# A change to a kernel

A Trainium2 kernel in raw Bass. Each change is traced through the code before it is run; then its result is given, and at the end why.

## The inputs

From the reference program:

~~~python
D_MODEL = 1024
BATCH = 1
SEQ = 256
DEPTH = 2
N_EVEN = (DEPTH + 1) // 2
N_ODD = DEPTH // 2
NORM_EPS = 1e-6
HEAD_DIM = 64
ROPE_DIM = HEAD_DIM // 4
ROPE_THETA = 500000.0
MASK_NEG = -1e30
RWKV_HEADS = 8
RWKV_WIDTH = RWKV_HEADS * HEAD_DIM
RWKV_DECAY_RANK = 32
RWKV_A_RANK = 32
RWKV_GATE_RANK = 96
RWKV_GN_EPS = 64e-5
RWKV_COLS = 3 * RWKV_WIDTH + RWKV_DECAY_RANK + RWKV_A_RANK + RWKV_GATE_RANK
RWKV_SPLITS = [RWKV_WIDTH, 2 * RWKV_WIDTH, 3 * RWKV_WIDTH, 3 * RWKV_WIDTH + RWKV_DECAY_RANK, 3 * RWKV_WIDTH + RWKV_DECAY_RANK + RWKV_A_RANK]
NSA_Q_HEADS = 8
NSA_KV_HEADS = 2
NSA_GROUP = NSA_Q_HEADS // NSA_KV_HEADS
NSA_WIDTH = NSA_Q_HEADS * HEAD_DIM
NSA_KV_WIDTH = NSA_KV_HEADS * HEAD_DIM
NSA_COLS = NSA_WIDTH + 6 * NSA_KV_WIDTH + 3 * NSA_Q_HEADS
NSA_SPLITS = [NSA_WIDTH + i * NSA_KV_WIDTH for i in range(7)]
CMP_BLOCK = 32
CMP_STRIDE = 16
CMP_HIDDEN = 2 * HEAD_DIM
SLC_BLOCK = 64
SLC_TOPN = 16
SLC_Q_CHUNK = 64
WINDOW = 512
WIN_BLOCK = 128
~~~

The reference program's inputs, by name, type and shape:

~~~text
x: float32 [1, 256, 1024]
norm_mix: float32 [2, 1024]
norm_ffn: float32 [2, 1024]
norm_final: float32 [1024]
hyb_w_in: float32 [1, 1024, 3000]
hyb_w_out: float32 [1, 1024, 1024]
rwkv_mu: float32 [1, 1696]
rwkv_w0: float32 [1, 512]
rwkv_w_up: float32 [1, 32, 512]
rwkv_a0: float32 [1, 512]
rwkv_a_up: float32 [1, 32, 512]
rwkv_g_up: float32 [1, 96, 512]
rwkv_k_k: float32 [1, 512]
rwkv_k_a: float32 [1, 512]
rwkv_r_k: float32 [1, 8, 64]
rwkv_gn_w: float32 [1, 512]
rwkv_gn_b: float32 [1, 512]
nsa_pe_k: float32 [1, 32, 64]
nsa_w1_k: float32 [1, 2048, 128]
nsa_b1_k: float32 [1, 128]
nsa_w2_k: float32 [1, 128, 64]
nsa_pe_v: float32 [1, 32, 64]
nsa_w1_v: float32 [1, 2048, 128]
nsa_b1_v: float32 [1, 128]
nsa_w2_v: float32 [1, 128, 64]
ssm_w_in: float32 [1, 1024, 5152]
ssm_conv_w: float32 [1, 4, 3072]
ssm_conv_b: float32 [1, 3072]
ssm_dt_bias: float32 [1, 32]
ssm_a_log: float32 [1, 32]
ssm_d: float32 [1, 32]
ssm_norm_w: float32 [1, 2048]
ssm_w_out: float32 [1, 2048, 1024]
moe_wg: float32 [2, 1024, 4]
moe_bg: float32 [2, 4]
moe_we: float32 [2, 1024, 32]
moe_be: float32 [2, 32]
moe_w_gate: float32 [2, 32, 1024, 512]
moe_w_up: float32 [2, 32, 1024, 512]
moe_w_down: float32 [2, 32, 512, 1024]
~~~

## The kernel

This version passes the check below. Parts that the changes do not touch are left out, as marked.

~~~python
import math
import numpy as np
import concourse.bass as bass
from concourse import mybir
from contextlib import ExitStack
F32 = mybir.dt.float32
F32R = mybir.dt.float32r
U32 = mybir.dt.uint32
I32 = mybir.dt.int32
ALU = mybir.AluOpType
ACT = mybir.ActivationFunctionType
AX = mybir.AxisListType
P = 128
D = 1024
SEQ = 256
HALVES = SEQ // P
KD = D // P
BANK = 512
NEG = -1e30
HEADS, HD = 8, 64
RW = HEADS * HD
# ... lines 22 to 28 left out
ROPE_HALF = 8
# ... lines 30 to 50 left out
    at, out = 0, {}
# ... lines 52 to 58 left out
CONST, NCONST = columns([("ident", 128), ("before", 128), ("upto", 128), ("ones", 128),
# ... lines 60 to 64 left out
FEAT, NFEAT = columns([("mu", 12), ("mu_wa", 1), ("mu_g", 1), ("w0", 4), ("a0", 4), ("k_k", 4),
# ... lines 66 to 68 left out
ROWS, NROWS = columns([("mix0", D), ("ffn0", D), ("mix1", D), ("ffn1", D), ("final", D), ("gn_w", RW),
                       ("gn_b", RW), ("dt_bias", MH), ("a_log", MH)])
def shape_tables():
    c = np.zeros((P, NCONST), np.float32)
    def put(name, v):
        at, n = CONST[name]
        c[:, at:at + n] = v.reshape(P, n)
    i = np.arange(P)
    put("ident", np.eye(P))
# ... lines 78 to 110 left out
class Count:
    def __init__(self, key, new):
        self.key, self.n, self.new = key, 0, new
    def one(self, mark=None):
        self.n += 1
        if mark is not None:
            assert mark not in self.new, mark
            self.new[mark] = (self.key, self.n)
        return 1
def build(nc, a, known, new):
    ctx = ExitStack()
    sem = lambda name: ctx.enter_context(nc.semaphore(name))
    pe_done, act_done, dve_done, pool_done = sem("pe_done"), sem("act_done"), sem("dve_done"), sem("pool_done")
    sems = {"pe": pe_done, "act": act_done, "dve": dve_done, "pool": pool_done}
    E = {k: Count(k, new) for k in sems}
    PE, AC, DV, PO = E["pe"], E["act"], E["dve"], E["pool"]
    def at(*mark):
        who, n = known.get(mark, ("pe", 1))
        return sems[who], n
    def sb(stack, name, shape, dt=F32):
        return stack.enter_context(nc.sbuf_tensor(name, shape, dt))
    bank = [ctx.enter_context(nc.psum_tensor(f"bank{i}", [P, BANK], F32)) for i in range(8)]
    h = sb(ctx, "h", [P, HALVES, D])
    cst = sb(ctx, "cst", [P, NCONST])
    feat = sb(ctx, "feat", [P, NFEAT])
    eps_n = sb(ctx, "eps_n", [P, 4])
    def C(name, rows=P):
        o, n = CONST[name]
        return cst[0:rows, o:o + n]
    def FT(name, rows=P):
        o, n = FEAT[name]
        return feat[0:rows, o:o + n]
    def row_src(name):
        o, n = ROWS[name]
        return a["rows"][0:1, o:o + n].to_broadcast([P, n])
    turn = {"n": {}, "at": {}, "last": [None] * 8}
    def take(pe, *job, pool=tuple(range(8))):
        n = turn["n"].get(pool, 0)
        turn["n"][pool] = n + 1
        b = pool[n % len(pool)]
        if turn["last"][b] is not None:
            pe.wait_ge(*at("read", *turn["last"][b]))
        turn["last"][b] = job
        new[("bank",) + job] = ("pe", b)
        return bank[b]
    def bank_of(*job):
        return bank[known.get(("bank",) + job, ("pe", 0))[1]]
    def rep(ap, n, axis=1):
        ap = ap.unsqueeze(axis)
        shape = list(ap.shape)
        shape[axis] = n
        return ap.to_broadcast(shape)
    warm = sb(ctx, "warm", [P, 16])
    warmed = [0]
    diag = sb(ctx, "diag", [P, HALVES, P])
    gain = sb(ctx, "gain", [P, D])
    rw = sb(ctx, "rw", [P, KD, LW])
    NORMS = ("mix0", "ffn0", "mix1", "ffn1", "final")
    def warm_table(act, func):
# ... lines 170 to 178 stand in the diff
            nc.scalar.activation(std[:, t:t + 1], ss[:, t:t + 1], ACT.Sqrt, scale=1.0 / D, bias=eps_n[:, 0:1]).then_inc(
                act_done, AC.one(("std", tag, t)))
# ... lines 181 to 187 stand in the diff
            nc.vector.reciprocal(rstd[:, t:t + 1], std[:, t:t + 1]).then_inc(dve_done, DV.one())
            dve.wait_ge(dve_done, DV.n)
            if turns:
                nc.vector.tensor_scalar(diag[:, t, :], C("ident"), rstd[:, t:t + 1], None, ALU.mult).then_inc(
                    dve_done, DV.one(("u", tag, t)))
            else:
                nc.vector.tensor_scalar(hg[:, t, :], hg[:, t, :], rstd[:, t:t + 1], None, ALU.mult).then_inc(
                    dve_done, DV.one(("u", tag, t)))
    def turn_pe(pe, tag, hg, tiles, pool=tuple(range(8))):
        for t in range(HALVES):
            pe.wait_ge(*at("u", tag, t))
            for q in range(tiles // 4):
                b = take(pe, "turn", tag, t, q, pool=pool)
                for k in range(4):
                    i = nc.tensor.matmul(b[:, k * P:(k + 1) * P], hg[:, t, (4 * q + k) * P:(4 * q + k + 1) * P],
                                         diag[:, t, :], start=True, stop=True)
                i.then_inc(pe_done, PE.one(("turn", tag, t, q)))
    def turn_act(act, tag, dst, tiles):
        for t in range(HALVES):
            for q in range(tiles // 4):
                act.wait_ge(*at("turn", tag, t, q))
                nc.scalar.copy(dst[:, 4 * q:4 * q + 4, t * P:(t + 1) * P],
                               bank_of("turn", tag, t, q)[:, :].rearrange("p (k t) -> p k t", k=4)).then_inc(
                    act_done, AC.one(("read", "turn", tag, t, q)))
    s_ld = {n: sem("ld_" + n) for n in ("x", "small", "gain", "w0", "w1", "w2", "par", "nsaw", "wj", "out", "rw", "ident")}
    loads = {n: 0 for n in s_ld}
    def got(name):
        return s_ld[name], loads[name]
    def load(eng, name, dst, src):
        loads[name] += 16
        eng.dma_start(dst, src).then_inc(s_ld[name], 16)
    def load_gain(sp, tag):
        n = NORMS.index(tag)
        if n:
            sp.wait_ge(*at("hg", NORMS[n - 1], 1))
        load(sp, "gain", gain[:, :], row_src(tag))
    def load_router(sp, layer):
        load(sp, "rw", rw[:, :, :], a["router"][layer].rearrange("(k p) n -> p k n", p=P))
    class Area:
        def __init__(self, at):
            self.at = at
        def __call__(self, name, shape, dt=F32):
            lo = self.at
            self.at = lo + 32 * (-(-4 * math.prod(shape[1:]) // 32))
            assert self.at <= AREA_END, name
            return nc.alloc_sbuf_tensor_at(name, shape, dt, offset=lo)
        def slots(self):
            return (self.at - AREA) // SLOT_BYTES
    AREA, AREA_END, SLOT_BYTES = 32 * (-(-nc.sbuf_base // 32)), nc.sbuf_usable_end, 4 * DC
    ring_area = Area(AREA)
    raw = ring_area("raw", [P, NSLOT, DC])
    hg_, uT_ = (Area(AREA + (NSLOT - 2 + i) * SLOT_BYTES) for i in range(2))
    hg_, uT_ = hg_("hg", [P, HALVES, D]), uT_("uT", [P, KD, SEQ])
    junk_ = Area(AREA + (NSLOT - 1) * SLOT_BYTES)("junk", [P, D])
    moe = Area(ring_area.at)
    ux = moe("ux", [P, HALVES, KD, P])
    comb, rank, hit, later = (moe(n, [P, HALVES, EXPERTS]) for n in ("comb", "rank", "hit", "later"))
    tiles_f, tiles_i = moe("tf", [P, 1]), moe("ti", [P, 1], I32)
    key = moe("key", [P, EXPERTS // 8, EXPERTS])
    count, caps = moe("count", [P, EXPERTS]), moe("caps", [P, EXPERTS])
    over = moe("over", [P, 4])
    high = moe("high", [P, 8])
    ranked, seq = moe("ranked", [P, EXPERTS], U32), moe("seq", [P, EXPERTS], I32)
    ss_, std_, rstd_ = (moe(n, [P, HALVES]) for n in ("ss", "std", "rstd"))
    lgT = moe("lgT", [P, SEQ])
# ... lines 253 to 268 left out
    raw_main = [sem(f"m_raw{c}") for c in range(NSLOT)]
    raw_over = [[sem(f"o{layer}_raw{c}") for c in range(OVER_RING * CHUNKS)] for layer in range(2)]
# ... lines 271 to 279 left out
    def load_ahead(sp, layer, first, last):
        for n in range(first, last):
# ... lines 282 to 310 left out
    par = hyb("par", [P, 4 * RW])
# ... lines 312 to 316 left out
    w2 = hyb("w2", [P, 2, HD])
# ... lines 318 to 353 left out
    wr = hyb("wr", [P, 2, KD, BANK])
    flat = lambda ap, *dims: ap.rearrange("p " + " ".join(dims) + " -> p (" + " ".join(dims) + ")")
    u = front[:, 0:2 * D].rearrange("p (t d) -> p t d", t=HALVES)
    junk = front[:, 3 * D:4 * D]
    w1 = front[:, :].rearrange("p (l m) -> p l m", m=P)
# ... lines 359 to 363 left out
    ring_ = flat(wr[:, :, :, :], "g", "k", "n")
    akr, xr_, wu = (ring_[:, 2 * D * i:2 * D * (i + 1)].rearrange("p (n x s) -> p n x s", n=SL, x=2) for i in range(3))
    lv = ring_[:, 6 * D:8 * D].rearrange("p (b n s) -> p b n s", b=2, n=SL)
    nrb = flat(z[:, :, :], "c", "t")[:, 0:3 * D].rearrange("p (n x s) -> p n x s", n=SL, x=3)
    qkf = flat(qk[:, :, :, :], "t", "n", "d")
    bh, kh = (qkf[:, D * i:D * (i + 1)].rearrange("p (c t) -> p c t", c=4) for i in range(2))
    kk2, rk = exc, dcy
    slots64 = lambda x: flat(x[:, :, :], "c", "t").rearrange("p (n s) -> p n s", n=SL)
    tri, triT, prod = slots64(amt), slots64(kk), slots64(kp)
    qt = cum[:, :, :].rearrange("p j (c s) -> p j c s", c=4)
    mt = exc[:, 0:2, :].rearrange("p j (c s) -> p j c s", c=4)
    gs = exc[:, 2:4, :].rearrange("p j (c s) -> p j c s", c=4)
    S = dd[:, :, :].rearrange("p j (c s) -> p j c s", c=4)
    gsq = prod.rearrange("p (t n) i -> p t n i", t=HALVES)
    r4, k4, v4 = zz[:, 0:4, :], zz[:, 4:8, :], zz[:, 8:12, :]
    g_up = par[0:G_RANK, RW:2 * RW]
    gn_w, gn_b = par[:, 2 * RW:3 * RW], par[:, 3 * RW:4 * RW]
    rp = pr[:, 0, :, :].rearrange("p n (t a) -> p n t a", t=HALVES)
    pcT = flat(mixr[0:NCMP, :, :], "t", "d").rearrange("p (n s) -> p n s", s=P)
    srcn, srcr = kh, dcy
    wo_n = [zz[:, 4 * i:4 * i + 4, :] for i in range(3)] + [bh]
    wo_n = [flat(x, "c", "t") for x in wo_n]
    wo_r = [flat(lv[:, 0], "n", "s"), flat(lv[:, 1], "n", "s"), flat(amt[:, :, :], "c", "t"),
            flat(xr_, "n", "x", "s")[:, 0:D]]
    DECAY = -math.exp(-0.5)
    SCALE = HD ** -0.5
    GRP = [(0, 512), (512, 512), (1024, 440), (1464, 512), (1976, 512), (2488, 512)]
    VG = 4 * HD + 24
    LO = [(VG, W_RANK + A_RANK), (VG + W_RANK + A_RANK, G_RANK)]
    NR, NK, NV = 0, 1, 2
    UNITS = [(t, br, g) for t in range(HALVES) for br in range(2) for g in range(KV)]
    LAST = LEVELS[-1]
    w_hyb = a["hyb_w_in"][0].rearrange("(k p) n -> p k n", p=P)
    wv_hyb = a["hyb_w_out"][0].rearrange("(k p) n -> p k n", p=P)
    slot = lambda t, e, c: t * HEADS + e * 4 + c
    at64 = lambda q: slice(CHK * q, CHK * q + CHK)
    head = lambda e, c: slice((2 * c + e) * HD, (2 * c + e + 1) * HD)
    chunk = lambda t, q: slice(t * P + CHK * q, t * P + CHK * (q + 1))
    tok = lambda t: slice(t * P, (t + 1) * P)
# ... lines 403 to 415 stand in the diff
            load(sp, "par", gn_w, row_src("gn_w"))
            load(sp, "par", gn_b, row_src("gn_b"))
            for x, n in enumerate("kv"):
                load(sp, "nsaw", w2[:, x, :], a["nsa_w2_" + n][0])
                load(sp, "nsaw", pe_[HD * x:HD * x + HD, :], a["pe_" + n])
            load_router(sp, 0)
            load_gain(sp, "ffn0")
            sp.wait_ge(*at("turn", "mix0", 1, 1))
            for x, n in enumerate("kv"):
                load(sp, "nsaw", w1[HD * x:HD * x + HD, :, :], a["nsa_w1_" + n][0].rearrange("(l d) m -> d l m", d=HD))
            for g in range(2, 6):
                sp.wait_ge(*at("group", g - 2))
                load(sp, f"w{g % 2}", wr[:, g % 2, :, 0:GRP[g][1]], w_hyb[:, :, GRP[g][0]:GRP[g][0] + GRP[g][1]])
            sp.wait_ge(*at("vt", 1))
            sp.wait_ge(*at("bt", 1))
            load(sp, "w2", zz[:, :, :].rearrange("p (k c) t -> p k (c t)", k=3), wv_hyb[:, 4:7, :])
            load(sp, "w2", wo_n[3], wv_hyb[:, 7, :])
            sp.wait_ge(*at("wu", 1, 1))
            for k in range(4):
                load(sp, "wj", wo_r[k], wv_hyb[:, k, :])
            sp.wait_ge(*at("out", 7))
            load_ahead(sp, 0, 0, hyb_attended)
            sp.wait_ge(*at("qs", 1, 1))
            load_ahead(sp, 0, hyb_attended, hyb_carried)
            sp.wait_ge(*at("turnr", 1))
            load_ahead(sp, 0, hyb_carried, hyb_half)
        @block.vector
        def _(dve):
            V = nc.vector
            def go(ins, *mark):
                ins.then_inc(dve_done, DV.one(mark or None))
            def did(ins, *mark):
                go(ins, *mark)
                dve.wait_ge(dve_done, DV.n)
            def shifted(g, j):
                dve.wait_ge(*at("read", "feat", g, j))
                c0 = 4 * g + 2 * j
# ... lines 453 to 462 left out
            def rope(x, cos, sin, t4, *mark):
                x1, x2 = x[..., 0:ROPE_HALF], x[..., ROPE_HALF:2 * ROPE_HALF]
                for i, (s, c) in enumerate(((x1, cos), (x2, sin), (x2, cos), (x1, sin))):
                    go(V.tensor_tensor(t4[i], s, c, ALU.mult))
                dve.wait_ge(dve_done, DV.n)
                go(V.tensor_tensor(x1, t4[0], t4[1], ALU.subtract))
# ... lines 469 to 477 left out
                    go(V.scalar_tensor_tensor(out=pr[:, i % 2, 2 * e:2 * e + 2, 0:w],
                                              in0=bank_of("s", i, e)[:, 0:2 * w].rearrange("p (m k) -> p m k", m=2),
                                              scalar=SCALE, in1=rep(mask, 2), op0=ALU.mult, op1=ALU.add),
                       "read", "s", i, e)
                dve.wait_ge(dve_done, DV.n)
                go(V.tensor_reduce(nmx[:, i, :], pr[:, i % 2, :, 0:w], AX.X, ALU.max, negate=True), "nmx", i)
            gv = gts[:, :, :].rearrange("p t (n b) -> p t n b", b=3)
            def output(i):
                t, br, g = UNITS[i]
                dve.wait_ge(*at("exp", i))
                did(V.reciprocal(den[:, i, :], den[:, i, :]))
                did(V.tensor_tensor(den[:, i, :], den[:, i, :], gv[:, t, g * GQ:(g + 1) * GQ, br + 1], ALU.mult))
                dve.wait_ge(*at("o", i))
                byhead = lambda ap: ap.rearrange("p (n i) -> p n i", i=HD)
                o = mixn[:, t, g * GQ * HD:(g + 1) * GQ * HD]
                ot = o if br == 0 else otmp[:, 0:GQ * HD]
                did(V.tensor_tensor(byhead(ot), byhead(bank_of("o", i)[:, 0:GQ * HD]), rep(den[:, i, :], HD, 2),
                                    ALU.mult), "read", "o", i)
                if br:
                    did(V.tensor_tensor(o, o, ot, ALU.add), "out", i)
            def compressed_turned(t):
                if t:
                    dve.wait_ge(*at("oc", 0))
                for e in range(2):
                    dve.wait_ge(*at("pcT", t, e))
                    go(V.tensor_copy(pcT[:, 4 * e:4 * e + 4, :],
                                     bank_of("pcT", t, e)[0:NCMP, :].rearrange("p (n s) -> p n s", n=4)),
                       "read", "pcT", t, e)
            def compressed_out(t):
                dve.wait_ge(*at("oc", t))
                did(V.tensor_tensor(otmp[:, :].rearrange("p (n i) -> p n i", i=HD),
                                    bank_of("oc", t)[:, :].rearrange("p (n i) -> p n i", i=HD),
                                    rep(gv[:, t, :, 0], HD, 2), ALU.mult), "read", "oc", t)
                did(V.tensor_tensor(mixn[:, t, :], mixn[:, t, :], otmp[:, :], ALU.add), "cmpout", t)
            nc.vector.memset(eps_n[:, 0:1], 1e-6)
            nc.vector.memset(eps_n[:, 1:2], GN_EPS)
            nc.vector.memset(eps_n[:, 2:3], 1e-5)
            nc.vector.memset(eps_n[:, 3:4], 0.0)
# ... lines 516 to 522 stand in the diff
            go(V.tensor_scalar(cpen[:, :, :], ok, 1.0, 1e30, ALU.subtract, ALU.mult))
            did(V.tensor_tensor(rkw[:, :, :], rep(C("headones"), 4), rep(FT("r_k"), 2, 2), ALU.mult), "rkw")
            dve.wait_ge(*at("read", "nsa", 1, 1))
            trig = [rep(C(n).rearrange("p (t d) -> p t d", t=HALVES), 2 * HEADS, 2) for n in ("cos", "sin")]
            rope(qk[:, :, :, :], *trig,
                 [rp[:, i].rearrange("p t (n d) -> p t n d", d=ROPE_HALF) for i in range(4)], "rope")
            dve.wait_ge(s_ld["nsaw"], 16 * 6)
            dve.wait_ge(*at("read", "cT"))
            for g in range(KV):
                for half in range(2):
                    go(V.tensor_tensor(blk[:, 16 * half:16 * half + 16, g * NCMP:(g + 1) * NCMP],
                                       cT[:, g, 16 * half:16 * half + 16 * NCMP].rearrange("d (n b) -> d b n", b=16),
                                       rep(pe_[:, 16 * half:16 * half + 16], NCMP, 2), ALU.add), "blk", g, half)
            shifted_lo(0, W_RANK + A_RANK, "mu_wa")
            shifted_lo(1, G_RANK, "mu_g")
            shifted(NK, 0)
            for x in range(2):
                dve.wait_ge(*at("hsg", x))
                go(V.tensor_tensor(hid[:, x, :], hid[:, x, :], hsg[:, x, :], ALU.mult), "hid", x)
            shifted(NK, 1)
            dve.wait_ge(dve_done, DV.n)
            go(V.tensor_tensor(kk[:, :, :], k4, rep(FT("k_k"), SEQ, 2), ALU.mult))
            dve.wait_ge(*at("cmp"))
            go(V.tensor_copy(cmpk[:, :, :, :], rep(bank_of("cmp")[0:NCMP, 0:2 * HD].rearrange(
                "p (g d) -> p g d", g=KV), 2, 2)))
            did(V.tensor_copy(cmpv[:, :, :], bank_of("cmp")[0:NCMP, 2 * HD:4 * HD].rearrange("p (g d) -> p g d", g=KV)),
                "read", "cmp")
            ctrig = [rep(C(n, NCMP), 2 * KV) for n in ("ccos", "csin")]
            rope(cmpk[:, :, :, :].rearrange("p g x d -> p (g x) d"), *ctrig,
                 [crp[:, i, :].rearrange("p (n d) -> p n d", d=ROPE_HALF) for i in range(4)], "crope")
            for c in range(4):
                dve.wait_ge(*at("dcy", c))
                go(V.tensor_tensor_scan(cum[:, c, :], C("scankeep"), dcy[:, c, :], 0.0, ALU.mult, ALU.add))
            dve.wait_ge(dve_done, DV.n)
            dve.wait_ge(*at("ksum"))
            go(V.tensor_scalar(rn[:, :], bank_of("ksum")[0:HEADS, 0:SEQ], 1e-24, None, ALU.max), "read", "ksum")
            go(V.tensor_tensor(exc[:, :, :], cum[:, :, :], dcy[:, :, :], ALU.subtract), "logs")
            dve.wait_ge(*at("kcT"))
# ... lines 561 to 668 left out
            dve.wait_ge(*got("par"))
# ... lines 670 to 694 left out
            new[("read", "g", 0)] = new[("S", 1)]
            def maps(j):
# ... lines 697 to 701 left out
                new[("read", "qm", j)] = ("dve", DV.n)
# ... lines 703 to 706 left out
                                    gs[:, j - 1], ALU.add), "read", "ms", j)
                did(V.tensor_tensor(S[:, j + 1], gs[:, j - 1], rep(scl[:, :, j], HD, 2), ALU.mult), "S", j + 1)
            maps(1)
            maps(2)
            maps(3)
            carried(1)
            output(7)
            carried(2)
            Y = mixr[:, :, :].rearrange("p t (n i) -> p t n i", i=HD)
            byhead = lambda ap: ap.rearrange("p (c e i) -> p e c i", e=2, i=HD)
            for t in range(HALVES):
                rows = slice(0, P) if t else slice(CHK, P)
                dve.wait_ge(*at("read", "y", t))
                for e in range(2):
                    dve.wait_ge(*at("qs", t, e))
                    go(V.tensor_tensor(byhead(mixr[rows, t, :])[:, e], byhead(mixr[rows, t, :])[:, e],
                                       bank_of("qs", t, e)[rows, 0:256].rearrange("p (c i) -> p c i", c=4),
                                       ALU.add), "read", "qs", t, e)
                dve.wait_ge(dve_done, DV.n)
                did(V.tensor_reduce(st8[:, t, :], Y[:, t], AX.X, ALU.add))
                did(V.tensor_scalar(st8[:, t, :], st8[:, t, :], 1.0 / HD, None, ALU.mult))
                did(V.tensor_tensor(Y[:, t], Y[:, t], rep(st8[:, t, :], HD, 2), ALU.subtract))
                did(V.tensor_tensor(gsq[:, t], Y[:, t], Y[:, t], ALU.mult))
                did(V.tensor_reduce(st8[:, t, :], gsq[:, t], AX.X, ALU.add), "gnsum", t)
            for t in range(HALVES):
                dve.wait_ge(*at("gnsqrt", t))
                did(V.reciprocal(st8[:, t, :], st8[:, t, :]))
                did(V.tensor_tensor(Y[:, t], Y[:, t], rep(st8[:, t, :], HD, 2), ALU.mult))
                did(V.tensor_tensor(mixr[:, t, :], mixr[:, t, :], gate[:, t, :], ALU.mult))
                did(V.tensor_tensor(mixr[:, t, :], mixr[:, t, :], pre[:, t, :], ALU.add), "mixr", t)
            for t in range(HALVES):
                for c in range(2):
                    dve.wait_ge(*at("join", "hyb", t, c))
                    go(V.tensor_tensor(h[:, t, c * BANK:(c + 1) * BANK], bank_of("join", "hyb", t, c)[:, :],
                                       h[:, t, c * BANK:(c + 1) * BANK], ALU.add), "read", "join", "hyb", t, c)
        @block.scalar
        def _(act):
# ... lines 744 to 752 stand in the diff
                act.wait_ge(*at("feat", g, j))
                A.copy(z[:, 4 * g + 2 * j:4 * g + 2 * j + 2, 1:SEQ + 1],
                       bank_of("feat", g, j)[:, :].rearrange("p (c t) -> p c t", c=2)).then_inc(
                    act_done, AC.one(("read", "feat", g, j)))
            def exps(i):
                t, br, g = UNITS[i]
                act.wait_ge(*at("nmx", i))
                for n in range(GQ):
                    s = pr[:, i % 2, n, 0:P * (t + 1)]
                    o = 2 * (n % 2) + n // 2
                    A.activation(s, s, ACT.Exp, bias=nmx[:, i, n:n + 1], accum_out=den[:, i, o:o + 1]).then_inc(
                        act_done, AC.one())
                new[("exp", i)] = ("act", AC.n)
            def weights_read(i):
                for q in range(UNITS[i][0] + 1):
                    act.wait_ge(*at("ptT", i, q))
                    if i >= 2:
                        act.wait_ge(*at("o", i - 2))
                    A.copy(pT[:, i % 2, 4 * q:4 * q + 4, :], bank_of("ptT", i, q)[:, :].rearrange(
                        "p (n s) -> p n s", n=4)).then_inc(act_done, AC.one(("read", "ptT", i, q)))
            for t in range(HALVES):
                act.wait_ge(*at("nsa", 0, t))
                A.copy(qk[:, t, 0:HEADS, :], bank_of("nsa", 0, t)[:, :].rearrange("p (n d) -> p n d", d=HD)).then_inc(
                    act_done, AC.one(("read", "nsa", 0, t)))
            for t in range(HALVES):
                act.wait_ge(*at("nsa", 1, t))
                b = bank_of("nsa", 1, t)
                A.copy(qk[:, t, HEADS:2 * HEADS, :].rearrange("p (n x) d -> p n x d", x=2),
                       rep(b[:, 0:4 * HD].rearrange("p (n d) -> p n d", d=HD), 2, 2)).then_inc(act_done, AC.one())
                A.copy(nsac[:, t, :], b[:, 4 * HD:8 * HD]).then_inc(act_done, AC.one(("read", "nsa", 1, t)))
            for t in range(HALVES):
                act.wait_ge(*at("nsa", 2, t))
                A.copy(nsav[:, t, :], bank_of("nsa", 2, t)[:, 0:VG]).then_inc(act_done, AC.one(("read", "nsa", 2, t)))
            act.wait_ge(*at("cT"))
            A.copy(cT[:, :, :], bank_of("cT")[:, :].rearrange("p (g t) -> p g t", g=KV)).then_inc(
                act_done, AC.one(("read", "cT")))
            for i, (c0, n) in enumerate(LO):
                act.wait_ge(*at("lo", i))
                A.copy(zlo[0:n, i, 1:SEQ + 1], bank_of("lo", i)[0:n, 0:SEQ]).then_inc(
                    act_done, AC.one(("read", "lo", i)))
            for j in range(2):
                act.wait_ge(*at("qT", j))
                A.copy(qT[:, 2 * j:2 * j + 2, :], bank_of("qT", j)[:, :].rearrange("p (n t) -> p n t", n=2)).then_inc(
                    act_done, AC.one(("read", "qT", j)))
            for br in range(2):
                act.wait_ge(*at("kT", br))
                A.copy(kT[:, br, :, :], bank_of("kT", br)[:, :].rearrange("p (n t) -> p n t", n=2)).then_inc(
# ... lines 800 to 808 left out
            for x, n in enumerate("kv"):
# ... lines 810 to 814 left out
                new[("read", "hid", "mm", x)] = ("act", AC.n)
# ... lines 816 to 820 left out
            for name, dst, bias in (("wup", dcy, "w0"), ("aup", amt, "a0")):
                for j in range(2):
# ... lines 823 to 827 left out
                    new[("read", name, j)] = ("act", AC.n)
# ... lines 829 to 837 left out
            for t in range(HALVES):
                act.wait_ge(*at("gup", t))
                A.copy(gate[:, t, :], bank_of("gup", t)[:, :]).then_inc(act_done, AC.one(("read", "gup", t)))
# ... lines 841 to 848 left out
            def by_slot(name, dst, t):
                act.wait_ge(*at(name, t))
                A.copy(dst[:, slot(t, 0, 0):slot(t, 2, 0), :].rearrange("p (e c) s -> p e c s", e=2),
                       byslot(bank_of(name, t))).then_inc(act_done, AC.one(("read", name, t)))
            def by_token(name, dst, t):
                act.wait_ge(*at(name, t))
                A.copy(dst[:, t, :], bank_of(name, t)[:, :]).then_inc(act_done, AC.one(("read", name, t)))
            def products_read(l):
                for g in range(2):
# ... lines 858 to 860 left out
                    A.copy(prod[:, HEADS * g:HEADS * g + HEADS, :],
# ... lines 862 to 864 left out
            A.copy(bon[:, :, :], bank_of("bon")[:, 0:2 * HEADS].rearrange("p (t n) -> p t n", t=2)).then_inc(
# ... lines 866 to 884 left out
            for t in range(HALVES):
                act.wait_ge(*at("akv", t))
                A.copy(xr_[:, slot(t, 0, 0):slot(t, 2, 0), 1, :],
# ... lines 888 to 892 left out
            weights_read(5)
            products_read(5)
            exps(6)
            weights_read(6)
            for t in range(HALVES):
                act.wait_ge(*at("wu", t, 0))
                A.copy(wu[:, slot(t, 0, 0):slot(t, 0, 4), :, :],
                       bank_of("wu", t, 0)[:, :].rearrange("p (c x s) -> p c x s", c=4, x=2)).then_inc(
                    act_done, AC.one(("read", "wu", t, 0)))
            exps(7)
            for j in range(1, NCHK - 1):
                act.wait_ge(*at("g", j))
                A.copy(gs[:, j - 1], bank_of("g", j)[:, 0:256].rearrange("p (c i) -> p c i", c=4)).then_inc(
                    act_done, AC.one(("read", "g", j)))
            weights_read(7)
            by_token("y", mixr, 0)
            by_token("y", mixr, 1)
            for t in range(HALVES):
                act.wait_ge(*at("turnn", t))
                A.copy(srcn[:, :, tok(t)], bank_of("turnn", t)[:, :].rearrange("p (k t) -> p k t", k=4)).then_inc(
                    act_done, AC.one(("read", "turnn", t)))
            for t in range(HALVES):
                act.wait_ge(*at("gnsum", t))
                A.activation(st8[:, t, :], st8[:, t, :], ACT.Sqrt, scale=1.0 / HD, bias=eps_n[:, 1:2]).then_inc(
                    act_done, AC.one(("gnsqrt", t)))
            for t in range(HALVES):
                act.wait_ge(*at("turnr", t))
                A.copy(srcr[:, :, tok(t)], bank_of("turnr", t)[:, :].rearrange("p (k t) -> p k t", k=4)).then_inc(
                    act_done, AC.one(("read", "turnr", t)))
        @block.tensor
        def _(pe):
            T = nc.tensor
            left, right = (0, 1, 2, 3), (4, 5, 6, 7)
            ident = C("ident")
            def weights(g):
                pe.wait_ge(s_ld[f"w{g % 2}"], 16 * (g // 2 + 1))
                return wr[:, g % 2]
            def by_tokens(g, n):
                w = weights(g)
                for t in range(HALVES):
                    b = take(pe, "nsa", g, t, pool=left)
                    for k in range(KD):
                        i = T.matmul(b[:, 0:n], uT[:, k, tok(t)], w[:, k, 0:n], start=(k == 0), stop=(k == KD - 1))
                    i.then_inc(pe_done, PE.one(("nsa", g, t)))
            def by_channels(g, kind, j):
                w = weights(g)
                b = take(pe, "feat", kind, j, pool=left)
                for c in range(2):
                    for k in range(KD):
                        i = T.matmul(b[:, c * SEQ:(c + 1) * SEQ], w[:, k, (2 * j + c) * P:(2 * j + c + 1) * P],
                                     uT[:, k, :], start=(k == 0), stop=(k == KD - 1))
                i.then_inc(pe_done, PE.one(("feat", kind, j)))
                if j:
                    new[("group", g)] = ("pe", PE.n)
            def turned(job, cols, pool):
                b = take(pe, *job, pool=pool)
                for n, x in enumerate(cols):
                    i = T.transpose(b[:, n * P:(n + 1) * P], x, ident)
                i.then_inc(pe_done, PE.one(job))
            turn_pe(pe, "mix0", u, KD)
            pe.wait_ge(s_ld["ident"], 16)
            pe.wait_ge(s_ld["small"], 32)
            pe.wait_ge(*at("read", "turn", "mix0", 1, 1))
            by_tokens(0, 512)
            new[("group", 0)] = ("pe", PE.n)
            by_tokens(1, 512)
            new[("group", 1)] = ("pe", PE.n)
            by_tokens(2, VG)
            pe.wait_ge(*at("read", "nsa", 1, 1))
            turned(("cT",), [nsac[:, t, tok(g)] for g in range(KV) for t in range(HALVES)], left)
            for x, (o, m) in enumerate(LO):
                b = take(pe, "lo", x, pool=left)
                for k in range(KD):
                    i = T.matmul(b[0:m, 0:SEQ], wr[:, 0, k, o:o + m], uT[:, k, :], start=(k == 0), stop=(k == KD - 1))
                i.then_inc(pe_done, PE.one(("lo", x)))
            new[("group", 2)] = ("pe", PE.n)
            pe.wait_ge(*at("rope"))
            two = lambda t, n: flat(qk[:, t, n:n + 2, :], "n", "d")
            for j in range(2):
                turned(("qT", j), [two(t, 4 * j + 2 * m) for m in range(2) for t in range(HALVES)], left)
            for br in range(2):
                turned(("kT", br), [two(t, HEADS + 4 * br + 2 * g) for g in range(KV) for t in range(HALVES)], left)
            by_channels(3, NK, 0)
            pe.wait_ge(*at("blk", 1, 1))
            bs = [take(pe, "hid", "mm", x, pool=left) for x in range(2)]
            for l in range(CBLK):
                for x in range(2):
                    i = T.matmul(bs[x][:, 0:KV * NCMP], w1[HD * x:HD * x + HD, l, :], blk[HD * x:HD * x + HD, l, :],
                                 start=(l == 0), stop=(l == CBLK - 1))
                    if l == CBLK - 1:
                        i.then_inc(pe_done, PE.one(("hid", "mm", x)))
            by_channels(3, NK, 1)
            pe.wait_ge(*at("hid", 1))
            b = take(pe, "cmp", pool=left)
            for x in range(2):
                for g in range(KV):
                    i = T.matmul(b[0:NCMP, (2 * x + g) * HD:(2 * x + g + 1) * HD],
                                 hid[:, x, g * NCMP:(g + 1) * NCMP], w2[:, x, :], start=True, stop=True)
            i.then_inc(pe_done, PE.one(("cmp",)))
            pe.wait_ge(*got("par"))
            pe.wait_ge(*at("tanh"))
            for x, name in enumerate(("wup", "aup")):
                lo = slice(W_RANK * x, W_RANK * (x + 1))
                for j in range(2):
                    b = take(pe, name, j, pool=right)
                    for c in (2 * j, 2 * j + 1):
                        i = T.matmul(b[:, (c % 2) * SEQ:(c % 2 + 1) * SEQ], par[lo, c * P:(c + 1) * P], lo3[lo, 0, :],
                                     start=True, stop=True)
# ... lines 1001 to 1009 left out
            for g in range(KV):
                i = T.transpose(b[:, g * NCMP:(g + 1) * NCMP], flat(cmpk[:, g, :, :], "x", "d"),
                                ident[0:NCMP, 0:NCMP])
# ... lines 1013 to 1039 left out
            def compressed_turned(t):
                for e in range(2):
                    pe.wait_ge(*at("pc", e))
                    b = take(pe, "pcT", t, e, pool=left)
                    for m in range(4):
                        i = T.transpose(b[0:NCMP, m * P:(m + 1) * P], pc[:, e, t, m, :], ident)
# ... lines 1046 to 1276 left out
            pe.wait_ge(s_ld["w2"], 32)
# ... lines 1278 to 1282 left out
            pe.wait_ge(s_ld["wj"], 64)
# ... lines 1284 to 1302 left out
    class Pass:
        def __init__(self, name):
            self.s = {k: sem(f"{name}_{k}") for k in EVENTS}
# ... lines 1306 to 1308 left out
    def experts(layer, then):
        tag = f"ffn{layer}"
        new[("h", tag, 0)] = new[("h", tag, 1)] = ("dve", DV.n)
# ... lines 1312 to 1332 left out
        def router_pe(pe):
            T = nc.tensor
            turn_pe(pe, tag, hg_, KD, pool=ACC)
            pe.wait_ge(s_ld["rw"], 16 * (layer + 1))
            pe.wait_ge(*at("read", "turn", tag, 1, 1))
            b = take(pe, "logits", tag, pool=ACC)
            for k in range(KD):
                lo = LW * (k % 2)
                i = T.matmul(b[lo:lo + LW, 0:SEQ], rw[:, k, :], uT_[:, k, :], start=(k < 2), stop=(k >= KD - 2))
# ... lines 1342 to 1431 left out
        def main_sync(sp, ps, b0, first, last):
# ... lines 1433 to 1435 left out
            for n in range(first, last):
# ... lines 1437 to 1462 left out
        def act_pass(act, ps, b0, p0, plan):
            S = ps.s
            def evict_x(half, gathered, taken, t, small):
                act.wait_ge(S[gathered], p0 + t + 1)
                dst, n = (xg_s, CAP_S) if small else (xg, CAP)
                nc.scalar.copy(dst[:, :, 4 * half:4 * half + 4, :].rearrange("p x k s -> p k x s"),
# ... lines 1469 to 1472 left out
            def run(t):
                small, next_small, first, last = pair_of(plan, t)
                n, to = (CAP_S, sg_s) if small else (CAP, sg[:, :, :])
                for odd in range(2):
                    e = t * 2 + odd
                    act.wait_ge(S["used"], USES * (b0 + e) + 2)
                    nc.scalar.copy(gus[:, :, :], bank[GU_BANK][:, :].rearrange("p (q j) -> p j q", j=4)).then_inc(
# ... lines 1480 to 1488 left out
        def dve_pass(dve, ps, b0, p0, plan, table, s0, sorts, rank):
# ... lines 1490 to 1494 left out
            def select(ids, small):
                to, slots = (sel_s, C("slots_s")[:, 0:CAP_S]) if small else (sel, C("slots")[:, 0:CAP])
# ... lines 1497 to 1501 left out
            def weigh(ids, small):
                for t in range(HALVES):
                    for x in range(2):
                        i = V.tensor_scalar(selw[:, t, x, :], C("slots_s") if small else C("slots"),
# ... lines 1506 to 1544 left out
            def run(t):
                small, next_small, first, last = pair_of(plan, t)
                n, gated, out = (CAP_S, sg_s, aT_s) if small else (CAP, sg[:, :, :], aT[:, :, :])
# ... lines 1548 to 1565 left out
        def pe_pass(pe, ps, b0, p0, plan, piece, opens, closes):
            S = ps.s
            T = nc.tensor
            def gather(half, done, small):
                src, n = (sel_s, 2 * CAP_S) if small else (sel, 2 * CAP)
# ... lines 1571 to 1575 left out
            def gather_a(t, small):
                pe.wait_ge(S["sel"], p0 + t + 1)
                gather(0, "ga", small)
            def gather_b(t, small):
                pe.wait_ge(S["xa"], p0 + t + 1)
                gather(1, "gb", small)
            def misc(t):
                pe.wait_ge(S["xb"], p0 + t + 1)
                pe.wait_ge(S["selw"], p0 + t + 1)
                for x in range(2):
                    for h_ in range(HALVES):
                        i = T.transpose(bank[SIDE_BANK][:, x * SEQ + h_ * P:x * SEQ + (h_ + 1) * P], selw[:, h_, x, :],
                                        C("ident"))
# ... lines 1589 to 1617 left out
            def turned(small):
                for j in range(4):
                    if small:
                        i = T.matmul(bank[TURN_BANK][:, j * CAP:(j + 1) * CAP], gus[:, j, :], C("ident64"), start=True,
                                     stop=True)
                    else:
                        i = T.transpose(bank[TURN_BANK][:, j * P:(j + 1) * P], gus[:, j, :], C("ident"))
# ... lines 1625 to 1657 left out
            def run(t):
                small, next_small, first, last = pair_of(plan, t)
                pe.wait_ge(S["xa"], p0 + t + 1)
                for odd in range(2):
                    e = t * 2 + odd
                    at_piece = lambda c: piece(2 * t + odd, c)
                    (project_s if small else project)(odd, t, at_piece)
                    if not first or odd:
                        pe.wait_ge(S["pt"], p0 + t + odd)
                        pe.wait_ge(S["y"], b0 + e)
                        scatter(1 - odd, opens and first)
                    pe.wait_ge(S["gus"], b0 + e + 1)
                    turned(small)
# ... lines 1671 to 1675 left out
                    (down_s if small else down)(at_piece)
# ... lines 1677 to 1749 left out
        turn["last"] = [None] * 8
# ... lines 1751 to 1758 left out
    mam.at = AREA + LAST * SLOT_BYTES
# ... lines 1760 to 1786 left out
    def load_group(sp, n):
        kind, g = MG[n]
        c0 = BANK * g + (DI if kind == "x" else 0)
        load(sp, f"w{n % 3}", wr2[:, n % 3, :, :], w_ssm[:, :, c0:c0 + BANK])
    def mixer_ahead(sp, b0):
        sp.wait_ge(main_pass.s["used"], USES * (b0 + EXPERTS - 3) + 2)
        load(sp, "small", wdt[:, :, :], w_ssm[:, :, DI + XBC:DI + XBC + MH])
        for i, name in enumerate(("dt_bias", "a_log")):
            load(sp, "small", mpar[:, i * MH:(i + 1) * MH], row_src(name))
# ... lines 1796 to 1799 left out
    new[("h", "mix1", 0)] = new[("h", "mix1", 1)] = ("dve", DV.n)
    with nc.Block(name="ssm", no_gpsimd_drain=True) as block:
        @block.sync
        def _(sp):
# ... lines 1804 to 1808 left out
            for g in range(GROUPS):
# ... lines 1810 to 1814 left out
                load(sp, ("wj", "par")[g % 2], wo2[:, g % 2, :, :], wv_ssm[:, 4 * g:4 * g + 4, :])
# ... lines 1816 to 1835 left out
        def _(dve):
# ... lines 1837 to 1857 left out
            def decays(i):
# ... lines 1859 to 1868 left out
                new[("dec", i)] = ("dve", DV.n)
# ... lines 1870 to 1891 left out
            dve.wait_ge(s_ld["small"], ring0["small"] + 48)
# ... lines 1893 to 1974 left out
        def _(act):
            A = nc.scalar
            def columns_read(h):
# ... lines 1978 to 1981 left out
                A.copy(xr[:, h % 4, :, 3:SEQ + 3], bank_of("xbc", G, j)[:, :].rearrange(
# ... lines 1983 to 1989 left out
            def tokens_read(g):
                for t in range(HALVES):
# ... lines 1992 to 1994 left out
                    A.copy(xt[:, g % 2, t, :], bank_of("xt", g, t)[:, :]).then_inc(
# ... lines 1996 to 2009 left out
            def root(g):
# ... lines 2011 to 2015 left out
                new[("read", "sum", g)] = ("act", AC.n)
            norm_act(act, "mix1", junk2, ss2, std2)
            turn_act(act, "mix1", uT2, KD)
            act.wait_ge(s_ld["small"], ring0["small"] + 48)
# ... lines 2020 to 2086 left out
        def _(pe):
            T = nc.tensor
            ident = C("ident")
            def project(n, j):
                kind, g = MG[n]
                pe.wait_ge(s_ld[f"w{n % 3}"], ring0[f"w{n % 3}"] + 16 * (n // 3 + 1))
# ... lines 2093 to 2099 left out
                if j:
                    new[("mgroup", n)] = ("pe", PE.n)
            def row(i):
                for e in range(2):
# ... lines 2104 to 2106 left out
                    T.matmul(b[:, 0:SEQ], ident[lo, n:n + 1].to_broadcast([MH, P]), csT[lo, :], start=True,
                             stop=True).then_inc(pe_done, PE.one(("row", i, e)))
            def tokens(g):
                for t in range(HALVES):
                    pe.wait_ge(*at("xc", 4 * g + 3))
                    b = take(pe, "xt", g, t)
                    for c in range(4):
                        i = T.transpose(b[:, c * P:(c + 1) * P], xc[:, 4 * g + c, t * P:(t + 1) * P], ident)
                    i.then_inc(pe_done, PE.one(("xt", g, t)))
            def pair(i):
# ... lines 2117 to 2128 left out
                new[("used", i)] = ("pe", PE.n)
# ... lines 2130 to 2136 left out
            pe.wait_ge(s_ld["small"], ring0["small"] + 48)
            pe.wait_ge(*at("read", "turn", "mix1", 1, 1))
# ... lines 2139 to 2155 left out
            for t in range(HALVES):
                i = T.transpose(b[0:2 * MH, t * P:(t + 1) * P], acs[:, t, :, :].rearrange("p x n -> p (x n)"), ident)
# ... lines 2158 to 2209 left out
            def joined(g):
                pe.wait_ge(*at("yn", 4 * g + 3))
                pe.wait_ge(s_ld[("wj", "par")[g % 2]], ring0[("wj", "par")[g % 2]] + 16 * (g // 2 + 1))
# ... lines 2213 to 2228 left out
    with ExitStack() as fin:
# ... lines 2230 to 2232 left out
        new[("h", "final", 0)] = new[("h", "final", 1)] = ("dve", DV.n)
        with nc.Block(name="final", no_gpsimd_drain=True) as block:
            @block.sync
            def _(sp):
                for t in range(HALVES):
                    sp.wait_ge(*at("u", "final", t))
                    load(sp, "out", a["out"][0, t * P:(t + 1) * P, :], o_f[:, t, :])
# ... lines 2240 to 2246 left out
_VECTORS = ("mu", "w0", "a0", "k_k", "k_a", "r_k")
def kernel(**inputs):
# ... lines 2249 to 2252 left out
    feat = _np.zeros((P, NFEAT), _np.float32)
    rows = _np.zeros((1, NROWS), _np.float32)
    def lay(name, v):
        o, n = FEAT[name]
        v = v.reshape(-1)
        if v.size >= P:
            feat[:, o:o + n] = v.reshape(n, P).T
        else:
            feat[0:v.size, o] = v
# ... lines 2262 to 2265 left out
    for name, key in (("w0", "rwkv_w0"), ("a0", "rwkv_a0"), ("k_k", "rwkv_k_k"), ("k_a", "rwkv_k_a"),
# ... lines 2267 to 2270 left out
    for name, v in (("mix0", x["norm_mix"][0]), ("mix1", x["norm_mix"][1]), ("ffn0", x["norm_ffn"][0]),
# ... lines 2272 to 2288 left out
    for i in range(2):
        at, _ = FEAT[f"rb{i}"]
        feat[0:EG, at], feat[EG:E0, at], feat[E0:LG, at] = x["moe_bg"][i], NEG, x["moe_be"][i]
    arrays["feat"], arrays["rows"], arrays["tables"] = feat, rows, shape_tables()
    known = {}
    for last in (False, True):
# ... lines 2295 to 2297 left out
        new = {}
        build(nc, ap, known, new)
        known = new
    r = _run(nc, [{f"in_{k}": v for k, v in arrays.items()}], core_ids=[0])
    return r.results[0]["out_0"]
~~~

## The check

Each version is built for the chip and then run in the instruction-level simulator with its race detector on. The run must end, and the outputs must be finite and agree with the reference within bounds. A version can fail by a data race, a semaphore race, a deadlock, NaN or inf, wrong values, a read of memory that it has not written, or a refusal by the build. The simulator fills memory that was never written with NaN and refuses most reads of bytes that still belong to an earlier tile.

## Change 1, to the kernel above

~~~diff
--- before.py
+++ after.py
@@ -170,9 +170,11 @@
         n = warmed[0]
         warmed[0] += 1
         nc.scalar.activation(warm[:, n:n + 1], eps_n[:, 3:4], func)
+    def ready(tag, t):
+        return (s_ld["x"], 16 * (t + 1)) if tag == "mix0" else at("h", tag, t)
     def norm_act(act, tag, junk, ss, std):
         for t in range(HALVES):
-            act.wait_ge(*at("h", tag, t))
+            act.wait_ge(*ready(tag, t))
             nc.scalar.activation(junk[:, :], h[:, t, :], ACT.Square, accum_out=ss[:, t:t + 1]).then_inc(
                 act_done, AC.one(("ss", tag, t)))
             act.wait_ge(act_done, AC.n)
@@ -181,7 +183,7 @@
     def norm_dve(dve, tag, std, rstd, hg, turns=True):
         dve.wait_ge(s_ld["gain"], 16 * (NORMS.index(tag) + 1))
         for t in range(HALVES):
-            dve.wait_ge(*at("h", tag, t))
+            dve.wait_ge(*ready(tag, t))
             nc.vector.tensor_tensor(hg[:, t, :], h[:, t, :], gain[:, :], ALU.mult).then_inc(
                 dve_done, DV.one(("hg", tag, t)))
             dve.wait_ge(*at("std", tag, t))
@@ -403,13 +405,16 @@
     with nc.Block(name="hyb", no_gpsimd_drain=True) as block:
         @block.sync
         def _(sp):
-            load(sp, "x", h[:, :, :], a["x"][0].rearrange("(t p) d -> p t d", p=P))
+            def first(g):
+                load(sp, f"w{g}", wr[:, g, :, 0:GRP[g][1]], w_hyb[:, :, GRP[g][0]:GRP[g][0] + GRP[g][1]])
+            load(sp, "x", h[:, 0, :], a["x"][0, 0:P, :])
             load(sp, "ident", cst[:, 0:P], a["tables"][:, 0:P])
             load_gain(sp, "mix0")
+            load(sp, "x", h[:, 1, :], a["x"][0, P:SEQ, :])
+            first(0)
+            load(sp, "small", feat[:, :], a["feat"])
             load(sp, "small", cst[:, P:], a["tables"][:, P:])
-            load(sp, "small", feat[:, :], a["feat"])
-            for g in range(2):
-                load(sp, f"w{g}", wr[:, g, :, 0:GRP[g][1]], w_hyb[:, :, GRP[g][0]:GRP[g][0] + GRP[g][1]])
+            first(1)
             load(sp, "par", par[0:W_RANK, 0:RW], a["rwkv_w_up"][0])
             load(sp, "par", par[W_RANK:W_RANK + A_RANK, 0:RW], a["rwkv_a_up"][0])
             load(sp, "par", par[0:G_RANK, RW:2 * RW], a["rwkv_g_up"][0])
@@ -516,7 +521,6 @@
             nc.vector.memset(z[:, :, 0:1], 0.0)
             nc.vector.memset(zlo[:, :, 0:1], 0.0).then_inc(dve_done, DV.one(("consts",)))
             dve.wait_ge(s_ld["ident"], 16)
-            dve.wait_ge(s_ld["x"], 16)
             norm_dve(dve, "mix0", std, rstd, u)
             dve.wait_ge(s_ld["small"], 32)
             ok = C("cmpok").rearrange("p (t n) -> p t n", t=HALVES)
@@ -744,9 +748,6 @@
             A = nc.scalar
             act.wait_ge(*at("consts"))
             warm_table(act, ACT.Sqrt)
-            act.wait_ge(s_ld["x"], 16)
-            A.copy(junk[:, 0:1], h[:, 0, 0:1]).then_inc(act_done, AC.one())
-            new[("h", "mix0", 0)] = new[("h", "mix0", 1)] = ("act", AC.n)
             norm_act(act, "mix0", junk, ss, std)
             turn_act(act, "mix0", uT, KD)
             def columns_read(g, j):
~~~

### Trace

1. The diff, hunk by hunk.
- Hunk 1 adds `ready(tag, t)`. For "mix0" it returns semaphore `ld_x` with value 16*(t+1); otherwise it returns the old mark. `norm_act` waits on it.
- Hunk 2 makes `norm_dve` wait on the same pair before reading `h[:, t, :]`.
- Hunk 3 splits the load of `h` into two DMAs on `ld_x`, one per half. It swaps the two "small" loads, puts `first(0)` before them and `first(1)` after them.
- Hunk 4 drops `dve.wait_ge(s_ld["x"], 16)`.
- Hunk 5 drops the ScalarE wait on x, the one-column copy into `junk`, and the marks ("h", "mix0", 0/1).

2. Shapes in hunk 3. `h` is [128, 2, 1024] and `SEQ` is 256. The destination `h[:, 0, :]` is 128 x 1024, and `a["x"][0, 0:P, :]` is rows 0..127, also 128 x 1024. The second load takes `h[:, 1, :]` from rows 128..255. Under "(t p) d -> p t d" row t*128+p went to partition p, half t, so the bytes land where they did before. No space changes.

3. `first(g)` for g = 0 and 1 has the same body as the removed loop: `wr[:, g, :, 0:512]` on w0 and w1, with `GRP[0]` = (0, 512) and `GRP[1]` = (512, 512). `GRP` and `w_hyb` are defined above the block. PE's `weights(0)` waits for w0 at 16*(0//2+1) = 16. The next w0 load is g = 2, which `sp.wait_ge(*at("group", 0))` holds until PE has passed that wait and finished its matmuls. So at most one w0 load is in flight at the wait for 16.

4. Could swapping the "small" loads expose a reader of `feat` or the tables? The two printed waits in this block are `dve.wait_ge(s_ld["small"], 32)` and `pe.wait_ge(s_ld["small"], 32)`. Both ask for the total of the two loads, so neither depends on which lands first.

5. The removed ScalarE copy. `at("consts")` still precedes `warm_table`, so `eps_n` is written before the Sqrt reads it. The `.then_inc` that is gone also took its `AC.one()`, and `AC.n` is counted while tracing, so later numbers shift together. The copy wrote only `junk[:, 0:1]`, which the Square overwrites in full with `junk[:, :]`. No reader is left without a writer.

6. The removed marks. The printed readers of ("h", tag, t) are the two `norm_` functions, and for "mix0" these now use `ready`. For "mix1" and "final" the marks are still set, and "ffn0" and "ffn1" are set in `experts`. Any reader in left-out lines cannot be judged.

7. The removed DVE wait. The ident wait stays, so `C("ident")` in the `diag` product is covered. `norm_dve` then waits for gain at 16*(0+1) = 16; the next gain load, "ffn0", waits for ("hg", "mix0", 1), so that count comes from a single DMA. Its first read of `h` comes after `ready("mix0", 0)`. The later `h` additions at "join" follow DVE's own t = 1 wait for 32, so both loads have landed by then.

8. The new waits by hand. For t = 0 both engines wait for `ld_x` >= 16, then read `h[:, 0, :]`. For t = 1 they wait for 32 and read `h[:, 1, :]`. Question: does 16 mean that the first DMA has landed? On the SP queue the order is x half 0, ident, gain, x half 1. `load` issues without waiting, and `load_gain` for n = 0 skips its `sp.wait_ge`. Nothing holds half 1 until half 0 has completed, so both DMAs are in flight with the same semaphore.

9. The arithmetic. A 128-partition tile uses k = 16, so each DMA makes sixteen +1 increments, one per SDMA engine. As the Trainium skill's page "DMA: Bandwidth & Descriptors" states, these engines finish independently, and with two DMAs in flight on one semaphore a wait for 16 can pass on early increments of the second. Per engine the increment is ordered after that engine's earlier writes, but nothing ties engine 3 to engine 9. A case: fifteen engines finish half 0, giving 15. One of them also finishes half 1, giving 16, while the last engine is still writing its eight partitions of half 0. The wait passes with those partitions stale.

10. Does something between the two loads close this? The ident and gain DMAs sit in the same rings, so an engine would have to be ahead by three transfers. That makes the case less likely in time but adds no order between engines. DVE's waits for ident >= 16 and gain >= 16 say that all engines passed those increments. Gain's increment on each engine is a strongly ordered write after half 0's data on that engine, so the DVE read may in fact be covered by data order. ScalarE, however, waits only for "consts" and `ld_x` before its Square on `h[:, 0, :]`, and "consts" is signalled before DVE's ident wait. So the ScalarE path has only the ambiguous count.

11. Other counters in the printed code for comparison: "nsaw" is awaited at 16*6, "w2" at 32, "wj" at 64, each the total of its loads on that semaphore in this block; the rings are gated by a mark from the reader. The wait for 16 out of 32 on `ld_x` is the only printed one here that an ungated second DMA can meet.

12. Weighing. Shapes, counts, removed waits and the load order close. What remains is `ld_x` >= 16, which increments of either x DMA can satisfy. The race is in the program's structure on every schedule, whereas stale bytes would appear only in unlucky timing, so wrong values or NaN rank below it. A data race on `h[:, 0, :]` is the consequence of the same wait and ranks second. The forecast is a semaphore race at the first wait on x.

Verdict before the run: it fails with a semaphore race (chance of passing: 10 in 100).

### Result

The version failed with a semaphore race.

~~~text
SemaphoreRace: Activation (I-672) waits for semaphore $104 ld_x >= 16, which can be met by SP (I-143) (incremented it to 16) and also by SP (I-146) (incremented it to 32): on hardware the wait may pass after either.
~~~

## Trying a fix

Steps 8 and 9 found this fault: Activation (I-672) is the first `ready("mix0", 0)` wait, for `ld_x >= 16`; SP (I-143) and SP (I-146), reaching 16 and 32, are the two ungated half loads. Each half needs its own semaphore, which keeps the loads unblocked.

~~~diff
--- before.py
+++ after.py
@@ -172,5 +172,5 @@
         nc.scalar.activation(warm[:, n:n + 1], eps_n[:, 3:4], func)
     def ready(tag, t):
-        return (s_ld["x"], 16 * (t + 1)) if tag == "mix0" else at("h", tag, t)
+        return (s_ld[("x", "x1")[t]], 16) if tag == "mix0" else at("h", tag, t)
     def norm_act(act, tag, junk, ss, std):
         for t in range(HALVES):
@@ -212,5 +212,5 @@
                                bank_of("turn", tag, t, q)[:, :].rearrange("p (k t) -> p k t", k=4)).then_inc(
                     act_done, AC.one(("read", "turn", tag, t, q)))
-    s_ld = {n: sem("ld_" + n) for n in ("x", "small", "gain", "w0", "w1", "w2", "par", "nsaw", "wj", "out", "rw", "ident")}
+    s_ld = {n: sem("ld_" + n) for n in ("x", "x1", "small", "gain", "w0", "w1", "w2", "par", "nsaw", "wj", "out", "rw", "ident")}
     loads = {n: 0 for n in s_ld}
     def got(name):
@@ -411,5 +411,5 @@
             load(sp, "ident", cst[:, 0:P], a["tables"][:, 0:P])
             load_gain(sp, "mix0")
-            load(sp, "x", h[:, 1, :], a["x"][0, P:SEQ, :])
+            load(sp, "x1", h[:, 1, :], a["x"][0, P:SEQ, :])
             first(0)
             load(sp, "small", feat[:, :], a["feat"])
~~~

Each `mix0` wait now asks for 16 on a semaphore that one DMA raises to 16, so only the half being read can satisfy it, on ScalarE and on VectorE. The patch costs one more semaphore; the rings and passes already take many, and some of those lines are left out. A left-out wait on `ld_x` for 32 would deadlock. Both risks look small, and no printed line shows a second fault. Chance of passing: 90 in 100.

The patched version passed the check.

The run confirms that separate counts remove the reported race and that no second fault showed; the patched version was not run on a chip. It cures the fault and keeps the split load without added order. It gives up one more semaphore. "Each half needs its own semaphore" is too strong: an SP wait for the first half before the second load would also cure it, at the cost of their overlap.

## Why change 1 failed

For an engine that has only this count to rely on, a wait for one DMA's count is safe only if the increments on that semaphore that it does not count are ordered after the wait or after the counted increments. The message reports that the second x DMA's increments can meet this wait, and the Trainium skill's DMA page describes how two DMAs in flight on one semaphore can do so. Before the change, one x DMA made 16 the full count. On a chip, early increments of the second DMA can let the wait pass while partitions are still stale, as seen in one test program on trn2; how often that happens here was not measured.

The trace in hindsight. The forecast was right. Step 8 found the ungated pair, which the message confirms; the sum in step 9 is not in the message. Step 10 rightly saw that ScalarE has only this count to rely on. Its remark that the DVE read "may in fact be covered" remains unsettled, because the message names only the Activation wait. Steps 6 and 11 speak of printed lines only; marks or waits in left-out lines were not seen. The data race ranked second in step 12 was not reported, and the patched version removes its cause along with the shared count.

To carry over. When one load is split into several DMAs on one semaphore, check every wait for less than the full total: unless the later DMA is ordered after that wait or after the increments it counts, its own increments can fill the count.
